# A change to a kernel

A Trainium2 kernel in raw Bass. Each change is traced through the code before it is run; then its result is given, and at the end why.

## The inputs

From the reference program:

~~~python
D_MODEL = 1024
BATCH = 1
SEQ = 128
DEPTH = 2
DEC_BATCH = 1
DEC_SEQ = 512
PAST_LEN = 128
GRID_W = 64
H_A = 4
D_A = 64
H_B = 4
D_B = 128
CONV_K = 5
CHUNK = 64
H_C = 4
D_C = 128
WIN_R = 8
WIN_C = 16
N_EXPERTS = 16
D_EXPERT = 1024
EC_FACTOR = 2
Q_BLOCK = 128
ROPE_BASE = 10000.0
EPS = 1e-6
NEG = -1e30
W_A = H_A * 2 * D_A
W_B = H_B * D_B
W_C = H_C * D_C
SPLIT_SIZES = (W_A, W_A, W_A,
               W_B, W_B, W_B, W_B,
               2 * H_B, 2 * H_B,
               W_C, W_C, W_C,
               D_MODEL, D_MODEL, D_MODEL)
D_IN = 3 * W_A + 4 * W_B + 4 * H_B + 3 * W_C + 3 * D_MODEL
kernel_name = 'hybrid_diffusion_prefix_trunk_step'
_drawn_inputs = setup_inputs
def setup_inputs(seed: int = 0) -> dict:
    key = jax.random.key(seed)
    keys = iter(jax.random.split(key, 40))
    def nrm(shape, scale):
        return jax.random.normal(next(keys), shape, jnp.float32) * scale
    D = D_MODEL
    dt = jnp.exp(jax.random.uniform(next(keys), (DEPTH, 2, H_B), jnp.float32, math.log(1e-3), math.log(1e-1)))
    return {
        'x_prompt': nrm((BATCH, SEQ, D), 1.0),
        'x_sample': nrm((DEC_BATCH, DEC_SEQ, D), 1.0),
        'c': nrm((DEC_BATCH, D), 1.0),
        'cache_diff_k': nrm((DEC_BATCH, DEPTH, PAST_LEN, H_A, 2 * D_A), 1.0),
        'cache_diff_v': nrm((DEC_BATCH, DEPTH, PAST_LEN, H_A, 2 * D_A), 1.0),
        'cache_na_k': nrm((DEC_BATCH, DEPTH, PAST_LEN, H_C, D_C), 1.0),
        'cache_na_v': nrm((DEC_BATCH, DEPTH, PAST_LEN, H_C, D_C), 1.0),
        'state_delta': nrm((DEC_BATCH, DEPTH, 2, H_B, D_B, D_B), 0.1),
        'c_ctx': nrm((D,), 1.0),
        'w_ada': nrm((DEPTH, D, 6 * D), 0.5 * D ** -0.5),
        'b_ada': nrm((DEPTH, 6 * D), 0.02),
        'g_norm1': 1.0 + nrm((DEPTH, D), 0.02),
        'g_norm2': 1.0 + nrm((DEPTH, D), 0.02),
        'w_in': nrm((DEPTH, D, D_IN), D ** -0.5),
        'conv_w': nrm((DEPTH, CONV_K, 3 * W_B), CONV_K ** -0.5),
        'a_log': jnp.log(jax.random.uniform(next(keys), (DEPTH, 2, H_B), jnp.float32, 1.0, 16.0)),
        'dt_bias': jnp.log(jnp.expm1(dt)),
        'g_onorm': 1.0 + nrm((DEPTH, D_B), 0.02),
        'lam_qk': nrm((DEPTH, 4, D_A), 0.1),
        'g_subln': 1.0 + nrm((DEPTH, 2 * D_A), 0.02),
        'rpb': nrm((DEPTH, H_C, 2 * WIN_R - 1, 2 * WIN_C - 1), 0.1),
        'w_br_a': nrm((DEPTH, W_A, D), W_A ** -0.5),
        'w_br_b': nrm((DEPTH, W_B, D), W_B ** -0.5),
        'w_br_c': nrm((DEPTH, W_C, D), W_C ** -0.5),
        'w_out': nrm((DEPTH, D, D), D ** -0.5),
        'w_router': nrm((DEPTH, D, N_EXPERTS), D ** -0.5),
        'w_e_gate': nrm((DEPTH, N_EXPERTS, D, D_EXPERT), D ** -0.5),
        'w_e_up': nrm((DEPTH, N_EXPERTS, D, D_EXPERT), D ** -0.5),
        'w_e_down': nrm((DEPTH, N_EXPERTS, D_EXPERT, D), D_EXPERT ** -0.5),
        'g_final': 1.0 + nrm((D,), 0.02),
    }
def setup_inputs(seed=0):
    import zlib
    import numpy as np
    out = dict(_drawn_inputs(seed))
    spreads = {}
    factors = {'cache_na_k': 3.719,
     'cache_na_v': 3.182,
     'state_delta': 3.342,
     'g_norm2': 6.615,
     'g_onorm': 8.0,
     'g_subln': 8.0,
     'rpb': 64.0,
     'g_final': 8.555}
    for name, (base, spread) in spreads.items():
        noise = np.random.default_rng([zlib.crc32(name.encode()), seed]).standard_normal(out[name].shape)
        drawn = base * np.exp(spread * noise) if base else spread * noise
        out[name] = __import__('jax').numpy.asarray(drawn.astype(out[name].dtype))
    for name, factor in factors.items():
        out[name] = (out[name] * factor).astype(out[name].dtype)
    return out
~~~

## The kernel

This version passes the check below. Parts that the changes do not touch are left out, as marked.

~~~python
import math
from contextlib import ExitStack
import numpy as np
import concourse.bass as bass
from concourse import mybir
F32 = mybir.dt.float32
U32 = mybir.dt.uint32
ALU = mybir.AluOpType
ACT = mybir.ActivationFunctionType
AX = mybir.AxisListType.X
P = 128
D = 1024
KD = D // P
DEPTH = 2
TS, TP = 512, 128
T = TS + TP
NT = T // P
NTS = TS // P
H = 4
BR = H * P
NE, DE = 16, 1024
SLS = 2 * TS // NE
SLP = 2 * TP // NE
SL = SLS + SLP
# ... lines 25 to 31 left out
EPS = 1e-6
# ... lines 33 to 62 left out
for _c, (_n, _i) in enumerate(PLAN):
# ... lines 64 to 75 left out
MOE_AT = {_m: _q for _q, _m in enumerate(MOE)}
NMOE = len(MOE)
MOE_DONE = {_m: _q + 1 + sum(_part == "d1" for _, _part in MOE[:_q + 1]) for _q, _m in enumerate(MOE)}
NDONE = NMOE + NE
LAYER_CHUNKS = PRE_CHUNKS + NMOE
FIRST_UNITS = 0
NROWS = 3
XTURNS = 4 * NT
SUMS = NT + NE - 1
XADDS = 10 + KD
LAST_ADDS = XADDS * (DEPTH - 1) + KD
SQADDS = KD - 2
MSLOTS = (0, 3, 1, 2, 4, 5)
MRING = len(MSLOTS)
assert PRE_CHUNKS % RING == 0 and NMOE % MRING == 0
def slot_of(c):
    l, q = c // LAYER_CHUNKS, c % LAYER_CHUNKS
    if q < PRE_CHUNKS:
        return q % RING, l * (PRE_CHUNKS // RING + NMOE // MRING) + q // RING + 1
    s, n = MSLOTS[(q - PRE_CHUNKS) % MRING], (q - PRE_CHUNKS) // MRING + 1
# ... lines 96 to 136 left out
def constants():
    c = np.zeros((P, CSTW + D + T), np.float32)
# ... lines 139 to 163 left out
    put("eps", np.full((P, 1), EPS))
    c[:, CSTW + D:] = np.arange(T)
# ... lines 166 to 170 left out
GAPS |= {(_i, _j): _q for _i in range(5) for _j, _q in enumerate(STEPS)}
# ... lines 172 to 182 left out
def drains():
    at, left, out = iter(fill_units()), 0, {}
    unit = next(at)
    left = unit[3]
    for gap, n in GAPS.items():
        out[gap] = []
        for _ in range(n):
# ... lines 190 to 192 left out
            if left == 0:
                out[gap].append(unit[:3])
                unit = next(at, None)
                left = unit[3] if unit else 0
# ... lines 197 to 204 left out
    out, at = {}, 0
# ... lines 206 to 253 left out
    def link(self, ins):
        self.mark(ins)
        self.wait()
def build(nc, A, O):
    with ExitStack() as ctx:
        sig = Signals(nc, ctx)
# ... lines 260 to 262 left out
        hT = sb("hT", KD * T)[:, :].rearrange("p (k t) -> p k t", k=KD)
# ... lines 264 to 284 left out
        def at(off, shape):
            n = int(np.prod(shape))
            v = arena[:, off:off + n]
            if len(shape) == 2:
                v = v.rearrange("p (a b) -> p a b", a=shape[0])
            if len(shape) == 3:
                v = v.rearrange("p (a b c) -> p a b c", a=shape[0], b=shape[1])
            return v
# ... lines 293 to 299 left out
        NS = 23880
        sqb, rt = at(NS, (2, T)), at(NS + 2 * T, (2, T))
# ... lines 302 to 312 left out
        for a, bufs in enumerate((GB, gL, gE)):
# ... lines 314 to 340 left out
        XE = [at(20992 + KD * (SLS + SLOTP) * i, (KD, SLS + SLOTP)) for i in range(2)]
        picked = [at(22528 + D * i, (D,)) for i in range(NROWS)]
        h2tok = at(15872, (NT, D))
# ... lines 344 to 347 left out
        best, slot = at(25760, (SL + 16,)), at(25856, (SL + 16,))
        gsam, gpro = at(25952, (NE,)), at(25968, (NE,))
        hid, hidp = at(12288, (512,)), at(12800, (256,))
        hidT, hidTp = at(13056, (4, 2, SLS)), at(13568, (2, 4, SLOTP))
        Y = [at(D * i, (D,)) for i in range(NROWS)]
        ysum = [at(3072 + D * t + 1024 * (t == NTS), (D,)) for t in range(NT)]
        iota, onehot = at(9856, (T,)), at(9216, (T,))
# ... lines 355 to 361 stand in the diff
        W = [work[:, 512 * i:512 * i + 512] for i in range(6)]
        SCORED = [(work[:, 1536 * i:1536 * i + T], work[:, 1536 * i + 2 * TS - TP:1536 * i + 3 * TS]) for i in range(2)]
        MAIN, CTX = (slice(0, TS), slice(TP, T)), (slice(TS, T), slice(0, TP))
        RPW = WINK + COLS
        scr = nc.dram_tensor("rpb_scratch", [DEPTH, H * (2 * WIN_R - 1), COLS * RPW], F32).ap()
        spill = nc.dram_tensor("spill", [DEPTH, len(SPILLED) + len(LATE), P, H * T], F32).ap()
        h2rows = [nc.dram_tensor(f"h2_rows{l}", [T, D], F32).ap() for l in range(DEPTH)]
        moesum = [nc.dram_tensor(f"moe_sum{l}", [T, D], F32).ap() for l in range(DEPTH)]
        gscr = nc.dram_tensor("decay_sums", [DEPTH, 2 * NT * H * P], F32).ap()
        nscr = nc.dram_tensor("delta_lower", [DEPTH, 2 * NT, 2, P, H * P], F32).ap()
        xspill = nc.dram_tensor("x_spill", [DEPTH, P, KD * T], F32).ap()
# ... lines 373 to 375 left out
        def tile_t(t):
            return slice(t * P, (t + 1) * P)
# ... lines 378 to 388 left out
        def last_banks(t):
            return ((W[0], W[1]), (W[3], W[4]), (W[2], W[5]))[t % 3]
# ... lines 391 to 404 left out
        lamc = sc[:, 188:189]
        lam4 = sc[:, 189:193]
        mx, nm, rs, cf = [[stat[:, 16 * i + a:16 * i + b] for i in range(2)] for a, b in ((0, 4), (4, 6), (6, 10), (10, 12))]
        mxp, nmp, rsp, cfp = [stat[:, 32 + 8 * i:40 + 8 * i] for i in range(4)]
        orms = sc[:, 220:240]
        sof = sc[:, 240:245]
# ... lines 411 to 417 stand in the diff
            def slot_free(c):
                l, q = c // LAYER_CHUNKS, c % LAYER_CHUNKS
                s = slot_of(c)[0]
                if q < PRE_CHUNKS + MRING and s == 3:
                    sp.wait_ge(sig["unit_computed"], unit_no(l, "wo"))
                elif q < PRE_CHUNKS + MRING and s == 4:
# ... lines 424 to 435 left out
            for l in range(DEPTH):
                def load_plan(q):
                    name, i = PLAN[q]
                    c = chunk_no(l, name, i)
                    if name == "ada":
                        if l and i == 1:
                            sp.wait_ge(sig["scattered"], 16 * SUMS * l)
# ... lines 443 to 489 left out
                sp.dma_start(xspill[l], xflat).then_inc(sig["x_moved"], 16)
# ... lines 491 to 504 left out
                sp.dma_start(O["new_diff_v"][0, l].rearrange("t h d -> t (h d)"), aV[:, NTS, :])\
# ... lines 506 to 538 left out
                for g in range(2, 6):
# ... lines 540 to 544 left out
                    if g == 2:
                        sp.dma_start(xflat, xspill[l]).then_inc(sig["x_moved"], 16)
# ... lines 547 to 551 left out
            for t in range(NT):
                sp.wait_ge(sig["y_ready"], t + 1)
                sp.dma_start(O["y_sample"][0, tile_t(t), :] if t < NTS else O["y_prompt"][0], ysum[t])\
                    .then_inc(sig["x_moved"], 16)
            sp.wait_ge(sig["x_moved"], 16 * (2 * DEPTH + NT))
        @block.gpsimd
        def _(pool):
# ... lines 559 to 561 left out
            for l in range(DEPTH):
# ... lines 563 to 577 left out
                if l:
                    pool.wait_ge(sig["x_added"], l * XADDS)
# ... lines 580 to 618 left out
                pool.wait_ge(sig["rows_cleared"], (1 + NROWS) * l + 1)
# ... lines 620 to 639 left out
                for i, (kk, vv) in enumerate((("cache_diff_k", "cache_diff_v"), ("cache_na_k", "cache_na_v"))):
# ... lines 641 to 645 left out
                def load_bias(h):
# ... lines 647 to 651 left out
                    for r in range(GROWS):
                        off = ((l * H + h) * (2 * WIN_R - 1) + WIN_R - 1 - r) * row + COLS - 1
                        pool.dma_start(bmt[h % 2][COLS * r:COLS * r + COLS, 0, :].rearrange("p (r x) -> p r x", r=GROWS),
                                       bass.AP(scr.tensor, off, [[RPW - 1, COLS], [row, GROWS], [1, WINK]]))\
                            .then_inc(sig[f"bias{h % 2}_loaded"], 16)
                def mask_bias(h):
                    b = bmt[h % 2]
                    raw = b[:, 0, :].rearrange("p (b a x) -> p a b x", b=NTS, a=2)
                    pool.wait_ge(sig[f"bias{h % 2}_loaded"], 16 * GROWS * (l * H // 2 + h // 2 + 1))
# ... lines 661 to 664 left out
                    for kind in range(3):
                        for half in range(2):
# ... lines 667 to 669 left out
                            if kind == 2 * half:
                                for s in range(2):
                                    x = slice(COLS // 2 * (1 - s), COLS // 2 * (2 - s))
                                    pool.tensor_tensor(out[:, 64 * s:64 * s + 64].rearrange("p (a b c) -> p a b c", a=2, b=NTS),
                                                       rel[:, :, :, x], mask[:, x].unsqueeze(1).unsqueeze(1)
                                                       .to_broadcast([P, 2, NTS, COLS // 2]),
                                                       ALU.add).then_inc(sig["bias_ready"], 1)
                            else:
                                pool.tensor_tensor(out.rearrange("p (a b c) -> p a b c", a=2, b=NTS), rel,
                                                   mask.unsqueeze(1).unsqueeze(1).to_broadcast([P, 2, NTS, COLS]), ALU.add)\
# ... lines 680 to 687 left out
                for b in range(NROWS):
                    pool.memset(picked[b][SLS:SLS + SLOTP, :], 0.0).then_inc(sig["rows_cleared"], 1)
                    pool.wait_ge(sig["rows_cleared"], (1 + NROWS) * l + b + 2)
                pool.wait_ge(sig["x_moved"], 16 * (2 * l + 2))
                for half in range(2):
# ... lines 693 to 696 left out
                    pool.tensor_tensor(x, x, xtmpp[:, half], ALU.add).then_inc(sig["prompt_added"], 1)
# ... lines 698 to 700 left out
                pool.indirect_dma_start(picked[0][0:SLS, :], None, h2rows[l][0:TS, :],
                                        bass.IndirectOffsetOnAxis(token[0:SLS, 0:1], 0))\
                    .then_inc(sig["rows0_loaded"], 16)
                pool.wait_ge(sig["rows0_loaded"], 16 * (l * len(range(0, NE + NROWS, NROWS)) + 1))
                pool.wait_ge(sig["prompt_rows_moved"], 32 * (l + 1))
                pool.wait_ge(sig["slots_ready"], 5 * l + 4)
                for e in range(NE + 1):
                    if e < NE:
                        if e >= NROWS:
                            pool.wait_ge(sig["rows_turned"], (NE + 1) * l + e - NROWS + 2)
                        rows, index = (slice(0, SL), token[:, e:e + 1]) if e else (slice(SLS, SL), first_prompt)
                        pool.indirect_dma_start(picked[e % NROWS][rows, :], None, h2rows[l],
                                                bass.IndirectOffsetOnAxis(index, 0))\
                            .then_inc(sig[f"rows{e % NROWS}_loaded"], 16)
                    if e == NROWS and l + 1 == DEPTH:
                        pool.wait_ge(sig["logits_rowed"], 2 * DEPTH)
                        pool.dma_start(frow, A["g_final"].partition_broadcast(P)).then_inc(sig["vectors_loaded"], 16)
                    if e >= 2:
                        s = e - 2
                        pool.wait_ge(sig["left_copied"], l * NE + s + 1)
                        pool.wait_ge(sig["right_copied"], l * NE + s + 1)
                        if s == 0:
                            pool.wait_ge(sig["sum_begun"], 16 * NT * (l + 1))
                        if l or s:
                            pool.wait_ge(sig["scattered"], 16 * (l * SUMS + s))
                        pool.indirect_dma_start(moesum[l], bass.IndirectOffsetOnAxis(token[:, s:s + 1], 0),
                                                Y[s % NROWS][0:SL, :], None, compute_op=ALU.add)\
                            .then_inc(sig["scattered"], 16)
# ... lines 729 to 734 stand in the diff
            tr = nc.tensor.transpose
            unit = [0]
            def begin(n):
                if n >= 2:
                    pe.wait_ge(sig["unit_emptied"], n - 1)
# ... lines 740 to 746 left out
            def project(l, name, i, src, kk=KD, wait=None, after=None):
                c = chunk_no(l, name, i)
                w = chunk_in(c)
                bank = begin(unit_no(l, name, i))
                for m in range(4):
                    for k in range(kk):
                        if wait and m == 0:
                            pe.wait_ge(*wait(k))
                        last = mm(bank[:, tile_t(m)], w[:, k, m * P:(m + 1) * P], src[:, k, TS:T],
# ... lines 756 to 759 left out
                for m in range(4):
                    bank = begin(unit_no(l, name, i, 1 + m))
                    for k in range(kk):
                        if wait and m == 0:
                            pe.wait_ge(*wait(KD + k))
                        last = mm(bank[:, :], w[:, k, m * P:(m + 1) * P], src[:, k, 0:TS],
# ... lines 766 to 791 left out
            def fill_rows(l, name, i):
                w = chunk_in(chunk_no(l, name, i))
                bank = begin(unit_no(l, name, i))
                for m in range(4):
                    for k in range(KD):
                        last = mm(bank[:, tile_t(m)], w[:, k, m * P:(m + 1) * P], hT[:, k, TS:T],
# ... lines 798 to 802 left out
                for m in range(4):
                    bank = begin(unit_no(l, name, i, 1 + m))
                    for k in range(KD):
                        last = mm(bank[:, :], w[:, k, m * P:(m + 1) * P], hT[:, k, 0:TS],
# ... lines 807 to 810 left out
            def fill_tokens(l, name, i):
                w = chunk_in(chunk_no(l, name, i))
                for t in range(NT):
                    big = begin(unit_no(l, name, i, t))
                    for k in range(KD):
                        last = mm(big[:, :], hT[:, k, tile_t(t)], w[:, k, :], start=k == 0, stop=k == KD - 1)
# ... lines 817 to 819 left out
            def late_units(l, i):
                for j in range(5):
# ... lines 822 to 825 left out
                    for s in range(KD):
                        if j == 0:
                            for k in range(4 * (s % 2), 4 * (s % 2) + 4):
                                m = s // 2
                                last = mm(ps[1][:, tile_t(m)], w[:, k, m * P:(m + 1) * P], hT[:, k, TS:T],
                                          start=k == 0, stop=k == KD - 1)
                        else:
                            last = mm(ps[1][:, :], w[:, s, (j - 1) * P:j * P], hT[:, s, 0:TS],
# ... lines 834 to 872 left out
            for l in range(DEPTH):
# ... lines 874 to 905 left out
                for i, s in enumerate(("qb", "kb", "vb", "zb")):
# ... lines 907 to 911 left out
                    project(l, s, 0, hT, wait=(lambda k: (sig["h_ready"], 2 * l * KD + k + 1)) if i == 0 else None,
# ... lines 913 to 1004 left out
                def branch(br):
# ... lines 1006 to 1054 left out
                    def weigh(h):
# ... lines 1056 to 1065 left out
                        else:
                            pe.wait_ge(sig["probs_copied"], NA * nb + 1 + NTS * (h + 1))
                            pe.wait_ge(sig["ctx_copied"], H * nb + h + 1)
                            bank = weighed(h)
# ... lines 1070 to 1119 left out
                def sub_sums():
                    for h in range(H):
                        pe.wait_ge(sig["tile_squared"], (H + 2) * l + h + 1)
# ... lines 1123 to 1137 left out
                for u in range(KD):
# ... lines 1139 to 1141 left out
                    bank = begin(wo_unit(l, half, m))
# ... lines 1143 to 1148 left out
                    if u == 4:
                        pe.wait_ge(sig["mod2_ready"], 2 * l + 2)
                        mm(W[0][:, 96:96 + 2 * NE], ones[:, :], wsum.rearrange("p g e -> p (g e)"), start=True, stop=True)
                        pe.wait_ge(sig["x_added"], XADDS * l + 4)
                        router_rows(0, W[2], slice(0, TS), 0)
                def wo_prompt(half, m):
                    bank = begin(wo_unit(l, half, None))
# ... lines 1156 to 1173 left out
                pe.wait_ge(sig["x_added"], XADDS * l + 8)
# ... lines 1175 to 1195 left out
                for half in range(2):
# ... lines 1197 to 1200 left out
                    pe.wait_ge(sig["tile_squared"], (H + 2) * l + H + half + 1)
# ... lines 1202 to 1218 left out
                tr(W[3][0:SLS, P:P + NE], slot[0:NE, 0:SLS], ident[0:NE, 0:NE]).then_inc(sig["slot_turned"], 1)
# ... lines 1220 to 1240 left out
                def turn_rows(e):
                    b = e % NROWS
                    pe.wait_ge(sig[f"rows{b}_loaded"], 16 * (l * len(range(b, NE, NROWS)) + e // NROWS + 1 + (b == 0) * (l + 1)))
# ... lines 1244 to 1247 left out
                def expert_chunk(e, part, runs=None):
                    n = moe_no(l, e, part)
                    w = chunk_in(l * LAYER_CHUNKS + PRE_CHUNKS + MOE_AT[e, part])\
                        .rearrange("p a b -> p (a b)").rearrange("p (k n) -> p k n", n=D)
                    kind, half = part[0], int(part[1])
                    big, low = dict(g=(ps[0], W[3]), u=(ps[1], W[4]), d=(W[2], W[5]))[kind]
                    if half == 0 and l * NE + e and (not runs or runs[0]):
# ... lines 1255 to 1258 left out
                        else:
                            pe.wait_ge(sig["left_copied"], l * NE + e)
                            pe.wait_ge(sig["right_copied"], l * NE + e)
# ... lines 1262 to 1270 left out
                    for wide in runs or ((True, False) if half == 0 else (False, True)):
                        for kk in range(4):
                            k = 4 * half + kk
                            x = hidT[:, kk, half, :] if kind == "d" else XE[e % 2][:, k, 0:SLS]
                            xp = hidTp[:, k % 2, k // 2, :] if kind == "d" else XE[e % 2][:, k, SLS:SLS + SLOTP]
# ... lines 1276 to 1296 left out
                pe.wait_ge(sig["rows0_loaded"], 16 * (l * len(range(0, NE + NROWS, NROWS)) + 1))
                turn_first(slice(0, SLS)).then_inc(sig["rows_turned"], 1)
# ... lines 1299 to 1302 left out
                pe.wait_ge(sig["rows0_loaded"], 16 * (l * len(range(0, NE + NROWS, NROWS)) + 2))
                turn_first(slice(SLS, SLS + SLOTP)).then_inc(sig["rows_turned"], 1)
# ... lines 1305 to 1323 left out
                final = Y[(NE - 1) % NROWS][0:SL, :]
                if l + 1 == DEPTH:
                    break
                modulate(l + 1, 0)
                pe.wait_ge(sig["left_copied"], NE * (l + 1))
                pe.wait_ge(sig["right_copied"], NE * (l + 1))
                pe.wait_ge(sig["scattered"], 16 * SUMS * (l + 1))
                for half in range(2):
                    for k in range(4):
                        mm(W[3 + half][:, tile_t(k)], ysum[NTS][:, tile_t(4 * half + k)], ident, start=True, stop=False)
                        last = mm(W[3 + half][:, tile_t(k)], final[:, tile_t(4 * half + k)], onehot[0:SL, TS:T],
                                  start=False, stop=True)
                    last.then_inc(sig["sum_turned"], 1)
                for k in range(KD):
                    if k >= 1:
                        pe.wait_ge(sig["x_added"], XADDS * (l + 1) - KD + k - 1)
                    mm(W[2 + 2 * (k % 2)][:, :], final[:, tile_t(k)], onehot[0:SL, 0:TS], start=True, stop=False)
                    for t in range(NTS):
                        last = mm(W[2 + 2 * (k % 2)][:, tile_t(t)], ysum[t][:, tile_t(k)], ident,
                                  start=False, stop=t == NTS - 1)
                    last.then_inc(sig["sum_turned"], 1)
                    if k in (1, 3, 5):
                        modulate(l + 1, (k + 1) // 2)
# ... lines 1347 to 1363 stand in the diff
            ch = Chain(act, sig["act_chain"])
            eps = C("eps")
            for half in range(2):
                act.dma_start(xT[:, 4 * half:4 * half + 4, :], A["x"][:, 4 * half:4 * half + 4, :])\
                    .then_inc(sig[f"x{half}_loaded"], 16)
            def unit(n):
# ... lines 1370 to 1375 left out
            def copy_unit(n, dst, f=ACT.Copy, scale=1.0):
                emptied(a_(dst, unit(n)[:, :], f, scale=scale))
# ... lines 1378 to 1385 left out
            def square(n, k, words=T):
                if k >= 2:
                    act.wait_ge(sig["square_added"], SQADDS * n + max(1, k - 2))
                a_(sqb[:, k % 2, 0:words], xT[:, k, 0:words], ACT.Square).then_inc(sig["squared"], 1)
            def root(n):
                act.wait_ge(sig["square_summed"], n + 1)
                act.wait_ge(sig["consts_loaded"], 16)
                a_(rt[:, 0, TS:T], W[1][:, 0:TP], ACT.Sqrt, bias=eps, scale=1.0 / D).then_inc(sig["rooted"], 1)
                a_(rt[:, 0, 0:TS], W[0][:, :], ACT.Sqrt, bias=eps, scale=1.0 / D).then_inc(sig["rooted"], 1)
            def norm(l):
                for k in range(KD):
                    act.wait_ge(sig["x_added"], XADDS * l - KD + k + 1)
# ... lines 1398 to 1402 left out
            def shift(n, base):
                for i, (g, cols) in enumerate(GRP[::-1]):
                    for k in range(KD):
                        act.wait_ge(sig["h_scaled"], (2 * n + i) * KD + k + 1)
                        a_(hT[:, k, cols], hT[:, k, cols], ACT.Identity, bias=mod[:, base + k, g:g + 1])\
# ... lines 1408 to 1420 left out
            for l in range(DEPTH):
                shift(l, 0)
                def drain(gap):
                    for name, i, j in DRAINS[gap]:
# ... lines 1425 to 1427 left out
                        if name == "ada":
                            if i % 4 == 3:
                                act.wait_ge(sig["x_moved"], 16 * (2 * l + 1))
# ... lines 1431 to 1433 left out
                        if n < NSTAGE:
                            act.wait_ge(sig["x_moved"], 16 * (2 * l + 1))
# ... lines 1436 to 1442 left out
                        else:
                            copy_unit(unit_no(l, name, i, j), stage[n % NSTAGE], scale=0.125 if name == "qa" else 1.0)
# ... lines 1445 to 1449 left out
                for i, s in enumerate(("qb", "kb", "vb")):
# ... lines 1451 to 1463 left out
                def keep_keys(t):
# ... lines 1465 to 1469 left out
                    for h in range(H):
                        last = a_(W[0][:, tile_t(h)], W[0][:, tile_t(h)], ACT.Square,
                                  accum_out=ssk[:, H * t + h:H * t + h + 1])
# ... lines 1473 to 1478 left out
                a_(gt2, gt2, ACT.Ln, bias=1.0).then_inc(sig["rates_ready"], 1)
# ... lines 1480 to 1492 left out
                a_(rk, rk, ACT.Sqrt).then_inc(sig["decays_ready"], 1)
# ... lines 1494 to 1527 left out
                a_(orms, orms, ACT.Sqrt).then_inc(sig["layer_rooted"], 1)
# ... lines 1529 to 1552 left out
                for br in range(2):
                    nb = 2 * l + br
                    def exps(i):
# ... lines 1556 to 1561 left out
                        if h < 0:
                            for g in range(H):
                                for c in range(2 - br):
                                    j = 2 * g + c
                                    last = a_(prob[p][:, c, tile_t(g)], s[2 * c][:, tile_t(g)], ACT.Exp,
                                              bias=nmp[:, j:j + 1], scale=1.0 if br == 0 else P ** -0.5,
                                              accum_out=rsp[:, j:j + 1])
                        elif br == 0:
                            for c in range(2):
                                last = a_(prob[p][:, c, :], SCORED[p][c], ACT.Exp, bias=nm[p][:, c:c + 1],
                                          accum_out=rs[p][:, c:c + 1])
# ... lines 1573 to 1630 left out
                for h in range(H):
                    a_(sq1[:, h, :], oaT[:, h, :], ACT.Square).then_inc(sig["tile_squared"], 1)
                for b, s in enumerate(BRANCHES):
                    for half in range(2):
# ... lines 1635 to 1640 left out
                        for m in range(4):
# ... lines 1642 to 1644 left out
                            if g == 1 and m == 1:
                                act.wait_ge(sig["sub_summed"], l + 1)
                                for h in range(H):
                                    a_(rt1[:, h, 0:TS], W[h][:, :], ACT.Sqrt, bias=eps, scale=1.0 / P)
                                a_(rt1[:, :, TS:T], h4(W[4]), ACT.Sqrt, bias=eps, scale=1.0 / P)\
# ... lines 1650 to 1653 left out
                switch_to(ACT.Sqrt)
                for u in range(KD):
                    emptied(a_(xtmp[:, u % 2, :], unit(wo_unit(l, u // 4, u % 4))[:, :], ACT.Copy,
                               scale=mod[:, 16 + u, 0:1]))
                    act.wait_ge(sig["x_added"], XADDS * l + u + 1)
                    square(2 * l + 1, u, TS)
                def route(i, tiles, cols, bank, sums):
                    act.wait_ge(sig["logits_rowed"], 2 * l + i + 1)
                    a_(affT[:, cols], bank[:, 0:cols.stop - cols.start], ACT.Copy).then_inc(sig["logits_copied"], 1)
                    act.wait_ge(sig["tokens_summed"], 2 * l + i + 1)
                    a_(rstd[:, tiles], sums[:, 0:tiles.stop - tiles.start], ACT.Sqrt, bias=eps, scale=1.0 / D)\
                        .then_inc(sig["tokens_rooted"], 1)
# ... lines 1666 to 1668 left out
                def gate_prompt(half):
                    bank = unit(wo_unit(l, half, None))
                    for k in range(4):
                        last = a_(xtmpp[:, half, k, :], bank[:, tile_t(k)], ACT.Copy, scale=mod[:, 16 + 4 * half + k, 1:2])
                    emptied(last)
                def keep_h(first, last_):
                    for n in range(first, last_):
                        t, half = n // 2, n % 2
                        act.wait_ge(sig["x_turned"], 4 * NT * l + n + 1)
                        a_(h2tok[:, t, 512 * half:512 * half + 512], W[4 + half][:, :], ACT.Copy, scale=rstd[:, t:t + 1])\
# ... lines 1679 to 1683 left out
                def keep_x(first, last_):
# ... lines 1685 to 1690 left out
                    for t in range(NT):
                        act.dma_start(moesum[l][tile_t(t), :], xrow[:, t, :]).then_inc(sig["sum_begun"], 16)
# ... lines 1693 to 1699 left out
                a_(sqp[:, 0:4, :], xT[:, 0:4, TS:T], ACT.Square).then_inc(sig["tile_squared"], 1)
                switch_to(ACT.Sqrt)
# ... lines 1702 to 1704 left out
                a_(sqp[:, 4:8, :], xT[:, 4:8, TS:T], ACT.Square).then_inc(sig["tile_squared"], 1)
# ... lines 1706 to 1708 left out
                act.dma_start(iota[0:SL, :], A["consts"][0:SL, CSTW + D:CSTW + D + T]).then_inc(sig["prompt_rows_moved"], 16)
# ... lines 1710 to 1723 left out
                    a_(hidTp, W[1][:, 0:256].rearrange("p (m q s) -> p m q s", m=2, q=4), ACT.Copy)\
                        .then_inc(sig["hidT_ready"], 1)
                for e in range(NE + 1):
                    if e:
                        copy_turned(e - 1)
                    if e < NE:
# ... lines 1730 to 1740 stand in the diff
            act.wait_ge(sig["scratch_moved"], 48 * DEPTH)
        @block.vector
        def _(dve):
            v_ = nc.vector
            ch = Chain(dve, sig["vec_chain"])
            TT, TSC, STT = v_.tensor_tensor, v_.tensor_scalar, v_.scalar_tensor_tensor
# ... lines 1747 to 1750 left out
            def norm_root(n, g):
                dve.wait_ge(sig["rooted"], 2 * n + 2 - g)
                cols = GRP[g][1]
                ch.link(v_.reciprocal(rt[:, 0, cols], rt[:, 0, cols]))
            def add_square(n, k, words=T):
                if 1 <= k < KD - 1:
# ... lines 1757 to 1760 left out
                    TT(total, total if k > 1 else sqb[:, 0, 0:words], sqb[:, k % 2, 0:words], ALU.add)\
                        .then_inc(sig["square_added"], 1)
            def norm_scale(g, col):
                cols = GRP[g][1]
                for k in range(KD):
                    STT(hT[:, k, cols], xT[:, k, cols], col(k, g), rt[:, 0, cols], ALU.mult, ALU.mult)\
# ... lines 1767 to 1776 left out
            for l in range(DEPTH):
# ... lines 1778 to 1786 left out
                ch.link(TT(mod[:, 0:16, :], mod[:, 0:16, :],
                           vcol[:, 0:16].unsqueeze(2).to_broadcast([P, 16, 2]), ALU.add))
                ch.link(STT(amod[:, 0], mod[:, 8:16, :], 1.0, vcol[:, V_G1:V_G1 + 8].unsqueeze(2).to_broadcast([P, KD, 2]),
                            ALU.add, ALU.mult))
# ... lines 1791 to 1803 left out
                for i, s in enumerate(("qb", "kb", "vb")):
                    for h in range(H):
# ... lines 1806 to 1811 left out
                        ch.link(TSC(dst, src[:, 0:T + 4], taps[0], None, ALU.mult))
                        for j in range(1, CONV):
                            last = STT(dst, src[:, j:j + T + 4], taps[j], dst, ALU.mult, ALU.add)
# ... lines 1815 to 1822 left out
                ch.link(TT(by_tile(gt1), ab[:, :, 0:8].rearrange("p t (d h) -> p t d h", d=2),
                           dtb.unsqueeze(1).to_broadcast([P, NT, 8]).rearrange("p t (d h) -> p t d h", d=2), ALU.add))
                STT(gt2, gt1, -1.0, gt1, ALU.mult, ALU.max).then_inc(sig["dt_abs"], 1)
                dve.wait_ge(sig["rates_ready"], 2 * l + 2)
                ch.mark(TSC(beta, beta, 1.0, None, ALU.add))
                ch.link(STT(gt1, gt1, 0.0, gt2, ALU.max, ALU.add))
                for d in range(2):
                    g, x = [y[:, 20 * d:20 * d + 20].rearrange("p (t h) -> p t h", t=NT) for y in (gg, gt1)]
                    last = STT(g, x, -1.0, nega[:, 4 * d:4 * d + 4].unsqueeze(1).to_broadcast([P, NT, H]), ALU.mult, ALU.mult)
                last.then_inc(sig["g_ready"], 1)
                ch.mark(v_.reciprocal(beta, beta))
# ... lines 1834 to 1908 left out
                def rotate(hook):
                    for (name, j), part in ROTATIONS[hook]:
# ... lines 1911 to 1921 left out
                        else:
                            TT(x, x, rot, ALU.add).then_inc(sig["rotated"], 1)
                for p in range(NG // 2):
# ... lines 1925 to 1964 left out
                    for a, (d, t, st) in enumerate(two):
                        ch.link(TT(gO[a], gO[a], h4(W[2 + a]), ALU.add))
                        ot = otok[:, t, :].rearrange("p (h c) -> p h c", h=H)
                        if ADDS[2 * p + a]:
                            dve.wait_ge(sig["o_added"], 2 * n + a)
                            TT(ot, ot, gO[a], ALU.add).then_inc(sig["o_added"], 1)
# ... lines 1971 to 1975 left out
                STT(orms, orms, 1.0 / P, ssq, ALU.mult, ALU.add).then_inc(sig["token_sums"], 1)
# ... lines 1977 to 1993 left out
                for br in range(2):
                    nb = 2 * l + br
                    if br:
# ... lines 1997 to 1999 left out
                        STT(amod[:, 1], mod[:, 32:40, :], 1.0, vcol[:, V_G2:V_G2 + 8].unsqueeze(2).to_broadcast([P, KD, 2]),
                            ALU.add, ALU.mult).then_inc(sig["mod2_ready"], 1)
# ... lines 2002 to 2005 left out
                    def maxima(i):
# ... lines 2007 to 2010 left out
                        if h < 0:
# ... lines 2012 to 2015 left out
                            scale = -1.0 if br == 0 else -P ** -0.5
                            mn = nmp.rearrange("p (g c) -> p g c", c=2)[:, :, 0:2 - br]
                            TSC(mn, m[:, :, 0:2 - br], scale, None, ALU.mult).then_inc(sig["maxima_ready"], 1)
# ... lines 2019 to 2032 left out
                    def combine(i):
# ... lines 2034 to 2040 left out
                        if h < 0:
# ... lines 2042 to 2046 left out
                            if br == 0:
# ... lines 2048 to 2050 left out
                                TT(cm, pc[0], cm, ALU.add).then_inc(sig["probs_ready"], 1)
# ... lines 2052 to 2055 left out
                        if br == 0:
# ... lines 2057 to 2059 left out
                            STT(comb[p], prob[p][:, 0, MAIN[0]], cf[p][:, 0:1], prob[p][:, 1, MAIN[1]], ALU.mult, ALU.add)\
                                .then_inc(sig["probs_ready"], 1)
                        else:
                            ch.link(v_.reciprocal(cf[p][:, 0:1], rs[p][:, 0:1]))
                            ch.mark(TSC(x, prob[p][:, 0, 2 * P:3 * P], cf[p][:, 0:1], None, ALU.mult))
                            TSC(comb[p][:, 0:2 * P], prob[p][:, 0, 0:2 * P], cf[p][:, 0:1], None, ALU.mult)\
# ... lines 2066 to 2073 left out
                def scale_sub(h):
                    if h == 0:
                        dve.wait_ge(sig["layer_rooted"], 3 * l + 3)
                        ch.link(TSC(vcol[:, V_GS:V_GS + 1], vcol[:, V_GS:V_GS + 1], 1.0 - lam0, None, ALU.mult))
                    ch.link(v_.reciprocal(rt1[:, h, :], rt1[:, h, :]))
                    STT(oaT[:, h, :], oaT[:, h, :], vcol[:, V_GS:V_GS + 1], rt1[:, h, :], ALU.mult, ALU.mult)\
                        .then_inc(sig["sub_scaled"], 1)
                dve.wait_ge(sig["late_stored"], 160 * (l + 1))
                for b in range(3):
                    for half in range(2):
                        def merge(dst, gate, prod):
                            if b == 0:
                                TT(dst, gate, prod, ALU.mult).then_inc(sig["merged_ready"], 1)
                            else:
                                ch.link(TT(prod, gate, prod, ALU.mult))
                                TT(dst, dst, prod, ALU.add).then_inc(sig["merged_ready"], 1)
# ... lines 2090 to 2103 left out
                v_.tensor_reduce(wsum, wsh.rearrange("p k g e -> p g e k"), AX, ALU.add)
# ... lines 2105 to 2108 left out
                ch.mark(v_.memset(best[0:NE, SL:SL + 16], 0.0))
                ch.link(v_.memset(slot[0:NE, SL:SL + 16], 0.0))
                dve.wait_ge(sig["x_moved"], 16 * (2 * l + 2))
                for u in range(KD):
                    dve.wait_ge(sig["unit_emptied"], wo_unit(l, u // 4, u % 4) + 1)
                    x = xT[:, u, 0:TS]
                    TT(x, x, xtmp[:, u % 2, :], ALU.add).then_inc(sig["x_added"], 1)
                    add_square(2 * l + 1, u, TS)
                def route(i, tiles):
# ... lines 2118 to 2123 left out
                    dve.wait_ge(sig["tokens_rooted"], 2 * l + i + 1)
                    ch.link(v_.reciprocal(rstd[:, tiles], rstd[:, tiles]))
                    dve.wait_ge(sig["logits_computed"], 2 * l + i + 1)
                    ch.link(TT(lg, folded, spread(rstd), ALU.mult))
                    ch.link(TT(lg, lg, added, ALU.add))
                    ch.link(v_.tensor_reduce(sof[:, tiles], lg, AX, ALU.max))
                    TT(lg, lg, spread(sof), ALU.subtract).then_inc(sig["logits_shifted"], 1)
                def shares(i, tiles):
# ... lines 2132 to 2134 left out
                    ch.link(v_.tensor_reduce(sof[:, tiles], aff[:, tiles, :], AX, ALU.add))
                    ch.link(v_.reciprocal(sof[:, tiles], sof[:, tiles]))
# ... lines 2137 to 2148 left out
                for i in range(SLS // 8):
                    pick(slice(0, TS), 0, i, SLS // 8 - 1)
                v_.tensor_copy(slot[0:NE, 0:SLS], rank[:, 0:SLS]).then_inc(sig["slots_ready"], 1)
                route(1, slice(NTS, NT))
                dve.wait_ge(sig["slot_turned"], 4 * l + 1)
                v_.tensor_copy(token[0:SLS, :], W[3][0:SLS, P:P + NE]).then_inc(sig["slots_ready"], 1)
                shares(1, slice(NTS, NT))
                dve.wait_ge(sig["aff_turned"], 2 * l + 2)
                ch.link(v_.tensor_copy(affK[0:NE, TS:T], W[3][0:NE, 2 * P:3 * P]))
                for i in range(SLP // 8):
                    pick(slice(TS, T), SLS, i, SLP // 8 - 1)
# ... lines 2160 to 2165 stand in the diff
                v_.tensor_copy(gpro, W[5][:, 0:NE]).then_inc(sig["slots_ready"], 1)
                def gate_up(e):
                    dve.wait_ge(sig["moe_computed"], moe_no(l, e, "u1") + 1)
                    dve.wait_ge(sig["hid_gated"], l * NE + e + 1)
                    TT(hid, ps[1][:, :], hid, ALU.mult)
                    TT(hidp, W[4][:, 0:256], hidp, ALU.mult).then_inc(sig["hid_ready"], 1)
                def modulate_rows(e, part=slice(0, 2)):
# ... lines 2173 to 2177 left out
                    groups = ((0, slice(0, SLS)), (1, slice(SLS, SLS + SLOTP)))
                    for b in range(2):
                        turned = W[b][:, 0:4 * (SLS + SLOTP)].rearrange("p (k s) -> p k s", k=4)
                        for g, cols in groups[part]:
                            scale = amod[:, 1, 4 * b:4 * b + 4, g].unsqueeze(2).to_broadcast([P, 4, cols.stop - cols.start])
                            ch.mark(TT(x[:, 4 * b:4 * b + 4, cols], turned[:, :, cols], scale, ALU.mult))
                    ch.wait()
                    for g, cols in groups[part]:
                        add = mod[:, 24:32, g].unsqueeze(2).to_broadcast([P, KD, cols.stop - cols.start])
                        last = TT(x[:, :, cols], x[:, :, cols], add, ALU.add)
                    last.then_inc(sig["xe_ready"], 1)
                def copy_rows(e):
                    dve.wait_ge(sig["moe_computed"], moe_no(l, e, "d1"))
                    dve.wait_ge(sig["slots_ready"], 5 * l + 5)
                    dve.wait_ge(sig["gates_ready"], l + 1)
                    if e >= NROWS:
                        dve.wait_ge(sig["scattered"], 16 * (l * SUMS + e - NROWS + 1))
                    y = Y[e % NROWS]
                    for c in range(4):
                        r = slice(SLOTP * c, SLOTP * c + SLOTP)
                        STT(y[SLS:SLS + SLOTP, 256 * c:256 * c + 256], W[5][r, 0:256], gpro[r, e:e + 1], gatep[r, :],
                            ALU.mult, ALU.mult)
                    dve.wait_ge(sig["moe_computed"], moe_no(l, e, "d1") + 1)
                    for half in range(2):
                        r = slice(SLS * half, SLS * half + SLS)
                        STT(y[0:SLS, 512 * half:512 * half + 512], W[2][r, :], gsam[r, e:e + 1], gates[r, :],
                            ALU.mult, ALU.mult).then_inc(sig[("left_copied", "right_copied")[half]], 1)
                modulate_rows(0, slice(0, 1))
                dve.wait_ge(sig["slots_ready"], 5 * l + 5)
                ch.link(v_.tensor_copy(aff[0:SL, 0, 0:1], token[:, NE - 1:NE]))
                dve.wait_ge(sig["prompt_rows_moved"], 32 * (l + 1))
# ... lines 2209 to 2215 stand in the diff
                    if e < NE:
                        gate_up(e)
                if l + 1 == DEPTH:
                    break
                for half in range(2):
                    dve.wait_ge(sig["sum_turned"], (KD + 2) * l + half + 1)
# ... lines 2222 to 2224 left out
                    last.then_inc(sig["x_added"], 1)
                for k in range(KD):
                    dve.wait_ge(sig["sum_turned"], (KD + 2) * l + 3 + k)
                    x = xT[:, k, 0:TS]
                    v_.tensor_copy(x, W[2 + 2 * (k % 2)][:, :]).then_inc(sig["x_added"], 1)
                    add_square(2 * l + 2, k - 1)
                keep_vectors(l + 1)
                dve.wait_ge(sig["x_added"], XADDS * (l + 1))
            def finish(t):
                dve.wait_ge(sig["tokens_rooted"], 2 * DEPTH + t + 1)
                ch.link(v_.reciprocal(orms[:, t:t + 1], orms[:, t:t + 1]))
# ... lines 2236 to 2250 stand in the diff
def laid_out(inputs):
    a = {name: np.asarray(x) for name, x in inputs.items()}
    out = {}
    def chunks(w, n):
        return w.reshape(DEPTH, w.shape[1] // P, P, n, 512).transpose(0, 3, 2, 1, 4)
    for name in ("w_e_gate", "w_e_up", "w_e_down"):
        out[name] = a.pop(name).reshape(DEPTH, NE, 2, KD // 2, P, D).transpose(0, 1, 2, 4, 3, 5)
    def columns_of(v):
        return v.reshape(DEPTH, -1, P).transpose(0, 2, 1)
    w, ab = a.pop("w_in"), SEG["ab"]
    out["w_in"] = chunks(np.concatenate([w[:, :, :ab], w[:, :, ab + 16:]], 2), 16)
    out["w_ab"] = w[:, :, ab:ab + 16].reshape(DEPTH, KD, P, 16).transpose(0, 2, 1, 3)
    out["w_router"] = a.pop("w_router").reshape(DEPTH, KD, P, NE).transpose(0, 2, 1, 3)
# ... lines 2264 to 2266 left out
    out["cond"] = np.stack([a.pop("c")[0], a.pop("c_ctx").reshape(D)]).reshape(2, KD, P).transpose(2, 0, 1)
    out["vectors"] = np.concatenate([columns_of(a.pop(n)) for n in ("b_ada", "g_norm1", "g_norm2", "conv_w", "g_onorm", "g_subln")], 2)
    return {**a, **out, "consts": constants()}
def kernel(**inputs):
# ... lines 2271 to 2273 left out
    arrays, A, O = {}, {}, {}
    for name, a in laid_out(inputs).items():
        a = np.ascontiguousarray(a)
        arrays[f"in_{name}"] = a
        A[name] = nc.dram_tensor(f"in_{name}", a.shape, F32, kind="ExternalInput").ap()
    for name, shape in _OUTS:
        O[name] = nc.dram_tensor(f"out_{name}", shape, F32, kind="ExternalOutput").ap()
    build(nc, A, O)
    r = run_bass_kernel_spmd(nc, [arrays], core_ids=[0])
    return tuple(r.results[0][f"out_{name}"] for name, _ in _OUTS)
~~~

## The check

Each version is built for the chip and then run in the instruction-level simulator with its race detector on. The run must end, and the outputs must be finite and agree with the reference within bounds. A version can fail by a data race, a semaphore race, a deadlock, NaN or inf, wrong values, a read of memory that it has not written, or a refusal by the build. The simulator fills memory that was never written with NaN and refuses most reads of bytes that still belong to an earlier tile.

## Change 1, to the kernel above

~~~diff
--- before.py
+++ after.py
@@ -355,7 +355,8 @@
         gates, gatep = at(15104, (512,)), at(15616, (256,))
         xrow = hT.rearrange("p k t -> p (k t)").rearrange("p (t d) -> p t d", t=NT)
         frow = at(10496, (D,))
-        ysq = at(NS, (D,))
+        tflat = hT.rearrange("p k t -> p (k t)")
+        ysq, late_rows = tflat[:, 0:D], tflat[:, D:2 * D]
         cond = at(5120, (2, KD))
         ps = [ctx.enter_context(nc.psum_tensor(f"unit{i}", [P, 512], F32)) for i in range(2)]
         work = ctx.enter_context(nc.psum_tensor("work", [P, 6 * 512], F32))
@@ -411,7 +412,7 @@
         rstd = sc[:, 245:250]
         slotu = ctx.enter_context(nc.sbuf_tensor("slotu", [P, SL + NE], U32))
         rank, token = slotu[0:NE, 0:SL], slotu[0:SL, SL:SL + NE]
-        first_prompt = slotu[0:SLP, 0:1]
+        first_prompt, last_prompt = slotu[0:SLP, 0:1], slotu[0:SLP, 1:2]
         block = ctx.enter_context(nc.Block())
         @block.sync
         def _(sp):
@@ -729,6 +730,15 @@
                 pool.wait_ge(sig["scattered"], 16 * (SUMS * (l + 1) - NT))
                 for t in range(NT):
                     pool.dma_start(ysum[NTS - t], moesum[l][tile_t(NTS - t), :]).then_inc(sig["scattered"], 16)
+            pool.indirect_dma_start(late_rows[0:SL, :], None, moesum[DEPTH - 1],
+                                    bass.IndirectOffsetOnAxis(token[:, NE - 1:NE], 0)).then_inc(sig["late_rows_loaded"], 16)
+            pool.wait_ge(sig["y_ready"], NT + 1)
+            pool.wait_ge(sig["x_moved"], 16 * (2 * DEPTH + NT))
+            pool.indirect_dma_start(O["y_sample"][0], bass.IndirectOffsetOnAxis(token[0:SLS, NE - 1:NE], 0),
+                                    late_rows[0:SLS, :], None).then_inc(sig["late_rows_loaded"], 16)
+            pool.indirect_dma_start(O["y_prompt"][0], bass.IndirectOffsetOnAxis(last_prompt, 0),
+                                    late_rows[SLS:SL, :], None).then_inc(sig["late_rows_loaded"], 16)
+            pool.wait_ge(sig["late_rows_loaded"], 48)
         @block.tensor
         def _(pe):
             mm = nc.tensor.matmul
@@ -1347,17 +1357,6 @@
                 norm_sum(2 * l + 2)
                 for _ in fold(l + 1, 3):
                     pass
-            pe.wait_ge(sig["left_copied"], NE * DEPTH)
-            for t in range(NT):
-                left, right = last_banks(t)
-                if t >= 3:
-                    pe.wait_ge(sig["x_added"], LAST_ADDS + t - 2)
-                mm(left[:, :], onehot[0:SL, tile_t(t)], final[:, 0:512], start=True, stop=True)\
-                    .then_inc(sig["sum_turned"], 1)
-                if t == 0:
-                    pe.wait_ge(sig["right_copied"], NE * DEPTH)
-                mm(right[:, :], onehot[0:SL, tile_t(t)], final[:, 512:1024], start=True, stop=True)\
-                    .then_inc(sig["sum_turned"], 1)
         @block.scalar
         def _(act):
             a_ = nc.scalar.activation
@@ -1730,11 +1729,19 @@
                         gate_hidden(e)
                 if l + 1 < DEPTH:
                     norm(l + 1)
+            act.wait_ge(sig["scattered"], 16 * SUMS * DEPTH)
             for t in range(NT):
-                act.wait_ge(sig["x_added"], LAST_ADDS + t + 1)
                 ch.link(a_(ysq, ysum[t], ACT.Square, accum_out=orms[:, t:t + 1]))
                 a_(orms[:, t:t + 1], orms[:, t:t + 1], ACT.Sqrt, bias=eps, scale=1.0 / D)\
                     .then_inc(sig["tokens_rooted"], 1)
+            for half in range(2):
+                act.wait_ge(sig["x_added"], LAST_ADDS + half + 1)
+                a_(ysq[0:SL, 512 * half:512 * half + 512], late_rows[0:SL, 512 * half:512 * half + 512], ACT.Square,
+                   accum_out=orms[0:SL, NT + half:NT + half + 1]).then_inc(sig["tile_squared"], 1)
+            act.wait_ge(sig["tile_squared"], (H + 2) * DEPTH + 2)
+            act.wait_ge(sig["x_added"], LAST_ADDS + 3)
+            a_(orms[0:SL, NT + 1:NT + 2], orms[0:SL, NT + 1:NT + 2], ACT.Sqrt, bias=orms[0:SL, NT:NT + 1], scale=1.0 / D)\
+                .then_inc(sig["tokens_rooted"], 1)
             act.wait_ge(sig["new_k_stored"], 32 * DEPTH)
             act.wait_ge(sig["new_v_stored"], 32 * DEPTH)
             act.wait_ge(sig["state_stored"], 32 * DEPTH)
@@ -2160,6 +2167,8 @@
                 TSC(slot[0:NE, SLS:SL], rank[:, SLS:SL], float(TS), None, ALU.add).then_inc(sig["slots_ready"], 1)
                 dve.wait_ge(sig["slot_turned"], 4 * l + 3)
                 v_.tensor_copy(first_prompt, W[3][0:SLP, P + NE:P + NE + 1])
+                if l + 1 == DEPTH:
+                    TSC(last_prompt, W[3][0:SLP, P + 2 * NE - 1:P + 2 * NE], -float(TS), None, ALU.add)
                 v_.tensor_copy(token[SLS:SL, :], W[3][SLS:SL, P:P + NE]).then_inc(sig["slots_ready"], 1)
                 dve.wait_ge(sig["slot_turned"], 4 * l + 4)
                 v_.tensor_copy(gsam, W[2][:, 0:NE])
@@ -2209,7 +2218,7 @@
                 ch.link(TSC(onehot[0:SL, :], iota[0:SL, :], aff[0:SL, 0, 0:1], None, ALU.is_equal))
                 modulate_rows(0, slice(1, 2))
                 for e in range(NE + 1):
-                    if e:
+                    if e and (e < NE or l + 1 < DEPTH):
                         copy_rows(e - 1)
                     if e + 1 < NE:
                         modulate_rows(e + 1)
@@ -2236,15 +2245,24 @@
                 STT(ysum[t], ysum[t], orms[:, t:t + 1], frow, ALU.mult, ALU.mult).then_inc(sig["y_ready"], 1)
             dve.wait_ge(sig["vectors_loaded"], 16 * DEPTH + 16)
             dve.wait_ge(sig["scattered"], 16 * SUMS * DEPTH)
-            for t in range(NT):
-                for half, bank in enumerate(last_banks(t)):
-                    dve.wait_ge(sig["sum_turned"], (KD + 2) * (DEPTH - 1) + 2 * t + half + 1)
-                    x = ysum[t][:, 512 * half:512 * half + 512]
-                    last = TT(x, bank[:, :], x, ALU.add)
-                last.then_inc(sig["x_added"], 1)
-                if t:
-                    finish(t - 1)
-            finish(NT - 1)
+            for t in range(3):
+                finish(t)
+            copy_rows(NE - 1)
+            final = Y[(NE - 1) % NROWS]
+            dve.wait_ge(sig["left_copied"], NE * DEPTH)
+            dve.wait_ge(sig["right_copied"], NE * DEPTH)
+            dve.wait_ge(sig["late_rows_loaded"], 16)
+            for half in range(2):
+                x = late_rows[0:SL, 512 * half:512 * half + 512]
+                TT(x, x, final[0:SL, 512 * half:512 * half + 512], ALU.add).then_inc(sig["x_added"], 1)
+            dve.wait_ge(sig["tile_squared"], (H + 2) * DEPTH + 1)
+            TSC(orms[0:SL, NT:NT + 1], orms[0:SL, NT:NT + 1], 1.0 / D, EPS, ALU.mult, ALU.add).then_inc(sig["x_added"], 1)
+            for t in range(3, NT):
+                finish(t)
+            dve.wait_ge(sig["tokens_rooted"], 2 * DEPTH + NT + 1)
+            ch.link(v_.reciprocal(orms[0:SL, NT + 1:NT + 2], orms[0:SL, NT + 1:NT + 2]))
+            STT(late_rows[0:SL, :], late_rows[0:SL, :], orms[0:SL, NT + 1:NT + 2], frow[0:SL, :], ALU.mult, ALU.mult)\
+                .then_inc(sig["y_ready"], 1)
 _OUTS = [("y_prompt", (1, TP, D)), ("y_sample", (1, TS, D)), ("new_diff_k", (1, DEPTH, TP, H, P)),
          ("new_diff_v", (1, DEPTH, TP, H, P)), ("new_na_k", (1, DEPTH, TP, H, P)),
          ("new_na_v", (1, DEPTH, TP, H, P)), ("new_state_delta", (1, DEPTH, 2, H, P, P))]
~~~

### Trace

1. The hunks in order.
   - `ysq` moves from `at(NS)` to `tflat[:, 0:D]` (hT words 0..1023). `late_rows` is hT words 1024..2047.
   - `last_prompt` is `slotu[0:SLP, 1:2]`.
   - Pool adds a gather from `moesum[1]`, two waits, two scatters to the outputs and a wait for 48 on `late_rows_loaded`.
   - PE loses the final onehot matmuls and their waits and increments.
   - ACT waits on `scattered`, roots the five tiles, then squares `late_rows` in two halves and roots once more (`tile_squared`, `x_added`, `tokens_rooted`, orms columns 5 and 6).
   - DVE writes `last_prompt`, skips the in-loop `copy_rows(15)` in the last layer, and gets a new tail.

2. Sizes: SLS = 64, SLP = 16, SL = 80, NT = 5, SUMS = 20, XADDS = 18, LAST_ADDS = 18 + 8 = 26. In the last layer x_added stands at 26 after the eight `wo` adds, as the old tail also assumed.

3. Are the hT bytes free? hT is also `xrow`. The DMAs `moesum[l] <- xrow` increment `sum_begun`, and Pool waits `16 * NT * (l + 1)` = 160 before the first last-layer scatter. Those reads of `xrow` have landed before the gather is issued. ACT's `ysq` writes follow `scattered` 640, which follows the same wait. No other printed line touches hT later in the last layer. The addresses behind `chunk_in` are left out, so a weight slot over hT can be neither shown nor excluded.

4. Does the gather read a complete `moesum`? Pool issues scatters s = 0..14 and waits `16 * (SUMS * 2 - NT)` = 560, which is 400 - 80 of layer 0's base plus this layer's fifteen. Correction: layer 0 gives 16 * 20 = 320, and fifteen more give 320 + 240 = 560. All fifteen accumulates have landed. The five `ysum` loads only read `moesum`, as does the gather, so their overlap is harmless. The gather fills rows 0..79, all that is read later.

5. Indices. Sample entries of `token[:, 15]` are 0..511. Prompt entries carry +512 from `TSC(slot[0:NE, SLS:SL], rank..., float(TS)...)`. Both index `moesum` [640, D] correctly. `token[0:SLS, ...]` indexes `y_sample`. `last_prompt` subtracts 512 and gives 0..127 for `y_prompt`. The rows of one expert are distinct, as the Trainium skill's DMA page requires of a scatter ("DMA: Bandwidth & Descriptors").

6. Who writes `last_prompt`? It reads W[3] column P+2*NE-1, where `first_prompt` reads P+NE for expert 0. Expert 15 is fifteen columns on, which is P+2*NE-1. The transpose with `slot_turned` 4l+3 is in left-out lines. A transpose of all NE experts fills columns P+NE..P+2*NE-1, and no printed line says otherwise. The bytes overlap rank column 1 on partitions 0..15, last read by the sample copy `slot[0:NE, 0:SLS]`, earlier on DVE. Later prompt picks use columns from SLS, and no next layer overwrites it. Pool's wait for `slots_ready` 5l+4 covers it through the following token copy, as for `first_prompt`. Its PSUM input starts at partition 0 with a 4-byte dtype, so the operand is legal.

7. Does deferring `copy_rows(15)` block anything? The Pool loop needs `left_copied` up to 16 + 15 = 31, which `copy_rows(14)` supplies at e = 15. PE's printed waits ask at most l*NE+e = 31 as well. DVE then waits `scattered` 640 and ACT waits the same; neither needs expert 15's copy. PE's last d1 depends on ACT's `copy_turned(15)`, which precedes ACT's new wait. The chain moves.

8. Inside `copy_rows(15)`: it waits for `scattered` 16*(20+13), so s = 12, the previous reader of Y[0], has finished. It reads W[5] after moe_computed(d1) and W[2] after one more. The deleted PE block was the only later writer of those banks, so nothing collides with them. `left_copied` and `right_copied` reach 32, and DVE waits for both before reading `final`; rows 64..79 were written earlier on the same queue, just as the scatters rely on.

9. ACT tiles: scattered 640 means every `ysum` load has landed. t = 0: Square to `ysq`, linked, then Sqrt, tokens_rooted 5. t = 2: 7. t = 4: 9. `finish(t)` waits 4+t+1 and writes `ysum[t]` after ACT's read. Each Square is linked before the next overwrites `ysq`. `frow` is covered by the retained `vectors_loaded` wait. Could the early squares hit live data at the old NS address? The new `ysq` leaves that range, which overlaps `picked`.

10. Late rows by hand. DVE waits `late_rows_loaded` 16; the other 32 come only after y_ready 6, so no foreign increment can meet it. TT half 0 gives x_added 27, half 1 gives 28. ACT squares half 0 at 27 into orms column 5 (tile_squared 13), half 1 at 28 into column 6 (14). DVE at 13 computes s0/D + EPS in column 5, x_added 29. ACT waits 14 and 29, then takes sqrt(s1/D + column 5) in column 6, tokens_rooted 10. That is the root of mean square plus eps over 1024 words. orms has 20 columns, so 5 and 6 are inside it.

11. Same-engine hazards. The Trainium skill's VectorE page says the DRAIN does not protect a same-engine read-after-write ("VectorE: DVE Perf Modes"). The last STT reads `late_rows` written by TT, but tokens_rooted 10 follows ACT's waits for both increments. Column 6's reciprocal is linked before its use as scalar. ACT's bias column was written by DVE and is covered by 29; its own accumulated column 6 by 14. The two half squares write disjoint halves of `ysq`.

12. Does the order of `finish(3)`, `finish(4)` matter? Their tokens_rooted 8 and 9 come before ACT's late squares, so no cycle arises. y_ready rises 1..5 in tile order and then 6, matching SP's per-tile waits.

13. Output overwrite. SP stores five tiles; x_moved reaches 16*(4+5) = 144, the full total, so those writes have landed. Pool waits y_ready 6 and x_moved 144 before scattering: the stale rows of expert 15 are replaced in order. The two scatters go to different tensors, and the final wait 48 counts all three DMAs. The AP shapes are 64 rows with 64 indices, and 16 rows from partition 64 with 16 indices at partition 0, the same form as the expert 0 gather.

14. Weighing: counts, waits and arithmetic close. The riskiest new access is the gather into hT while expert 15 still computes; the `sum_begun` wait closes it against `xrow`, with the left-out slot addresses as the remaining doubt. Next is the left-out width of the prompt transpose. The forecast is a pass.

Verdict before the run: it passes the check (chance of passing: 82 in 100).

### Result

The version passed the check.

## Why change 1 passed

A near version failed with a data race:

~~~text
RaceCondition: Single-core race (core 0)
READ(hT) without proper synchronization with prior op WRITE(hT) that updates late_rows_loaded to 16, but this READ only waited on late_rows_loaded >= 0. The prior op is SDMA packets on SWDGE queue 0 (qPoolDynamic) engines 0,1,2,3,4,5,6,7,8,9,10,11,12,13,14,15 (#288 on engine 0).
Prior Instruction I-1723 :  PL DMACopy out=[dt.float32@hT_set+1024:[[5120, 80], [1, 1024]]] in=[dt.float32@moe_sum1_set:[[1024, 640], [1, 1024]], dt.uint32@slotu_set+95:[[96, 80], [1, 1]], R[Pool_last_index_1721]] queue=qPoolDynamic mode=Copy oob_is_err=True cce_op=AluOpType.bypass single_packet=False ant_dge_precooked=False  update:S[late_rows_loaded]+=16
[cut]
~~~

From that version to this one:

~~~diff
--- before.py
+++ after.py
@@ -84,5 +84,5 @@
 SUMS = NT + NE - 1
 XADDS = 10 + KD
-LAST_ADDS = XADDS * (DEPTH - 1)
+LAST_ADDS = XADDS * (DEPTH - 1) + KD
 SQADDS = KD - 2
 MSLOTS = (0, 3, 1, 2, 4, 5)
~~~

The tail could most easily have broken where ACT squares `late_rows`. ACT never waits on `late_rows_loaded`. It relies on DVE, which waits `dve.wait_ge(sig["late_rows_loaded"], 16)` before its two adds, and on `act.wait_ge(sig["x_added"], LAST_ADDS + half + 1)`.

That wait only means something if `LAST_ADDS` equals the count already reached. Layer 0 gives XADDS = 18 and the eight `wo` adds of layer 1 give 8, so 26. The constant `XADDS * (DEPTH - 1) + KD` is 26, and ACT waits for 27, 28 and then 29, which only the tail's own increments can reach.

In the near version the constant was 18. The waits became 19, 20 and 21, already met by the `wo` adds of layer 1. ACT's read of `late_rows` in hT still followed `scattered` 640, but no wait ordered it after the gather or after DVE's adds. The message says this: a READ(hT) that had waited only for `late_rows_loaded >= 0`, against the gather I-1723 into `hT_set+1024`, the first word of `late_rows`. The reading instruction is cut off; likely it is ACT's first Square.

The deciding rule, that a DMA's data has landed once its full completion count has arrived, is in the Trainium skill's DMA page; the message shows a read that had waited for none of that count.

On a chip. No chip run of this version is shown, and a pass in the simulator leaves that open.

The trace in hindsight. Steps 2 and 10 decided it: `x_added` stands at 26, so the waits for 27, 28 and 29 can be met only by DVE's tail, which follows `late_rows_loaded` 16. The near version, with 18, shows what the 26 prevents. Step 4 opens with a muddled sum and rightly corrects it to 320 + 240 = 560. Step 3 left the weight-slot addresses behind `chunk_in` open, and step 6 assumed the width of the left-out prompt transpose. The pass settles both for the simulator: no overlap was reported and the outputs agreed. Step 14 named the gather against `xrow` as the riskiest access, while the near failure was the read after that gather, which step 10 had counted.

To carry over. When a new reader learns of a DMA's landing only through another engine's counter, add up every earlier increment of that counter and check that the awaited value lies above that sum.
